# Two adaptive-norm layers mixing attention, HGRN and pooling, then PEER experts

A Trainium2 kernel in raw Bass, and a series of changes to it. Each change is traced through the code, then its result is given.

The kernel runs two layers over 256 tokens of width 1024, written as one instruction stream per engine with explicit semaphores. A prologue multiplies the conditioning vector by eight weight chunks into PSUM, and the vector engine adds each chunk onto a bias row already loaded in `ada`. Each layer then steps over eight heads: while head m is attended, scanned and mixed, the tensor engine projects head n in six units through the three PSUM banks of `B_Z`, announcing units on `s_z`, and the scalar engine evacuates them and counts on `s_zev`. A second phase routes tokens to experts, gathers rows of `peer_u` and `peer_v` by indirect DMA, and sums the `peer_v` rows in PSUM. Within the vector engine a chain semaphore, raised by `ch` and awaited by `ch.sync()`, orders dependent instructions.

## The inputs

The reference program's inputs, by name, type and shape:

~~~text
x: float32 [1, 256, 1024]
c: float32 [1, 1024]
ada_w: float32 [2, 1024, 6144]
ada_b: float32 [2, 6144]
norm_mix_g: float32 [2, 1024]
w_in: float32 [2, 1024, 11264]
diff_lambda: float32 [2, 4, 64]
diff_subln_g: float32 [2, 128]
pool_w: float32 [2, 4, 256, 256]
pool_scale: float32 [2, 1024]
hgrn_lower_bounds: float32 [2, 1024]
hgrn_norm_g: float32 [2, 128]
w_out: float32 [2, 1024, 1024]
norm_ffn_g: float32 [2, 1024]
peer_w_query: float32 [2, 1024, 2048]
peer_sub_keys: float32 [2, 2, 128, 128]
peer_u: float32 [2, 16384, 1024]
peer_v: float32 [2, 16384, 1024]
final_g: float32 [1024]
~~~

## The kernel

This version passes the check below. Parts that the changes do not touch are left out, as marked.

~~~python
import math
from contextlib import ExitStack
import concourse.bass as bass
from concourse import mybir
F32 = mybir.dt.float32
U32 = mybir.dt.uint32
U8 = mybir.dt.uint8
I32 = mybir.dt.int32
ALU = mybir.AluOpType
ACT = mybir.ActivationFunctionType
AX = mybir.AxisListType.X
P = 128
D = 1024
T = 256
NT = T // P
DEPTH = 2
KC = D // P
HEADS = 8
PAIRS = HEADS // 2
SECT = 11
AQ, AK, AV, PP, HQ, HF, HI, HG, ZA, ZP, ZR = range(SECT)
LEVELS = 7
CROSS = LEVELS
WINDOWS = (2, 4, 8, 16)
EPS = 1e-6
FLOOR = 1e-20
MASKED = -1e33
NEXP = 16384
TOPK = 16
GROUP = 4
GROUPS = TOPK // GROUP
HGROUPS = NT * GROUPS
LGROUPS = HEADS * HGROUPS
CH = 256
ADA_CHUNKS = 2 * D // CH
BLOCKS = (3, 2)
BLOCK0 = (0, 3 * HEADS)
BIG = 2.0 ** 32
LN_BIG = 32 * math.log(2.0)
B_Z = (0, 1, 2)
B_S0, B_S1, B_LA, B_LB, B_O = 3, 4, 5, 6, 7
B_Q, B_SC, B_ADA = 0, 1, (2, 3, 4, 5)
B_ACC = 4
B_WO = ((0, 1), (2, B_LB))
B_KEYS = B_S1
B_H = ((B_S0, B_LA), (B_S1, B_O))
UNITS = 6
MIX_CHAIN = tuple(150 + 2 * n for n in BLOCKS)
PEER_CHAIN = 99
def lambda_init(layer):
    return 0.8 - 0.6 * math.exp(-0.3 * layer)
def mixed(l):
    return (HEADS + 1) * l + 1
def dotted(l):
    return (LGROUPS + 1) * l + 1
def summed(l):
    return (LGROUPS + 4) * l + 4
class Chain:
    def __init__(self, eng, sem):
        self.eng, self.sem, self.base, self.n = eng, sem, 0, 0
    def __call__(self, ins):
        ins.then_inc(self.sem, 1)
        self.n += 1
    def sync(self):
        self.eng.wait_ge(self.sem, self.base + self.n)
def build(nc, x, c, ada_w, ada_b, norm_mix_g, w_in, diff_lambda, diff_subln_g, pool_w, pool_scale,
          hgrn_lower_bounds, hgrn_norm_g, w_out, norm_ffn_g, peer_w_query, peer_sub_keys,
          peer_u, peer_v, final_g, out):
    with ExitStack() as ctx:
        def sb(name, shape, dt=F32):
            return ctx.enter_context(nc.sbuf_tensor(name, shape, dt))
        def sem(name):
            return ctx.enter_context(nc.semaphore(name))
        PS = ctx.enter_context(nc.psum_tensor("PS", [P, 8, 512], F32))
        def bank(b):
            return PS[:, b, :]
# ... lines 77 to 79 left out
        ada = sb("ada", [P, 6, D])
        braw = sb("braw", [P, 2, 4, CH])
        gain = braw[:, 1].rearrange("p k n -> p (k n)")
        ones = sb("ones", [P, P])
# ... lines 84 to 87 left out
        vbuf = wbuf[1][:, 0:2 * GROUP * D].rearrange("p (b s d) -> p b s d", b=2, s=GROUP)
        ring = [sb(f"ring{j}", [P, KC * CH]) for j in range(2)]
        ringv = [r[:].rearrange("p (k n) -> p k n", k=KC) for r in ring]
        XD = ring[0][:].rearrange("p (l t) -> p l t", l=8)
        PW = 16 + T
        pt = [ring[1][:, i * 2 * PW:(i + 1) * 2 * PW].rearrange("p (h t) -> p h t", h=2) for i in range(2)]
        pooled = ring[1][:, 4 * PW:4 * PW + 2 * T].rearrange("p (h t) -> p h t", h=2)
        AT = ring[1][:, 4 * PW + 2 * T:4 * PW + 2 * T + 384].rearrange("p (b q) -> p b q", b=3)
        MSZ = 3328
        M = sb("M", [P, 2 * MSZ])
        firstv = ringv + [wbuf[1][:, i * KC * CH:(i + 1) * KC * CH].rearrange("p (k n) -> p k n", k=KC)
                          for i in range(2)]
        def mreg(j, off, n):
            return M[:, j * MSZ + off:j * MSZ + off + n]
# ... lines 102 to 123 left out
        AH = sb("AH", [P, 3, P])
# ... lines 125 to 199 left out
        s_tp = sem("s_tp")
        s_hTa, s_hTd = sem("s_hTa"), sem("s_hTd")
        s_z, s_zev = sem("s_z"), sem("s_zev")
        s_F, s_ln = sem("s_F"), sem("s_ln")
# ... lines 204 to 223 left out
        WTAIL = range(-(-2 * GROUP * D // (SECT * P)), KC)
        def brow(v, n):
            return v.rearrange("(o n) -> o n", o=1).to_broadcast([P, n])
        def block_part(l, jm, p):
            return (jm * BLOCKS[l] + p) % 2
        def block_cols(m, p):
            return m * CH if p == 2 else m * (2 * CH) + (2 * D + p * CH)
        def apart(eng):
            eng.nop(nofuse=True)
        block = ctx.enter_context(nc.Block())
        @block.sync
        def _(sp):
# ... lines 236 to 238 left out
            def load_small(l):
                sp.dma_start(lamr[:], brow(diff_lambda[l].rearrange("a n -> (a n)"), 256)).then_inc(s_small, 16)
                sp.dma_start(subg[:], brow(diff_subln_g[l], P)).then_inc(s_small, 16)
                sp.dma_start(ng[:], brow(hgrn_norm_g[l], P)).then_inc(s_small, 16)
            adaf = ada[:].rearrange("p a n -> p (a n)")
            def load_bias_row(l, lo, hi):
                sp.dma_start(adaf[0:1, lo:hi], ada_b[l:l + 1, lo:hi]).then_inc(s_bias, 16)
            def load_gain(v):
                sp.dma_start(gain, brow(v, D)).then_inc(s_gain, 16)
            def load_first(i):
                sp.dma_start(firstv[i % 4], ada_w_v[0][:, :, i * CH:(i + 1) * CH]).then_inc(s_r[i % 4], 16)
            def load_wq(l, h, j):
                sp.dma_start(ringv[j], wq_v[l][:, :, bass.ds(h * CH, CH)]).then_inc(s_r[j], 16)
            for i in range(4):
                load_first(i)
            sp.dma_start(adaf[:, 0:2 * D], brow(ada_b[0, 0:2 * D], 2 * D)).then_inc(s_bias, 16)
            sp.dma_start(xs[:], x[0].rearrange("(t p) d -> p t d", p=P)).then_inc(s_x, 16)
            for i in range(4, ADA_CHUNKS):
                sp.wait_ge(s_chunk, i - 3)
                load_first(i)
                if i == 4:
                    load_gain(norm_mix_g[0])
            load_small(0)
            for l in range(DEPTH):
                def load_w(h, j, chunks=range(KC)):
                    for k in chunks:
                        sp.dma_start(wz[j][:, k], w_in_v[l][k][:, :, bass.ds(h * P, P)]).then_inc(s_w[j], 16)
                def load_pool(g):
                    sp.dma_start(pwt[:], pool_w[l, bass.ds(g, 1), :, :].rearrange("o (h p) d -> p (o h) d", p=P)
                                 ).then_inc(s_pw, 16)
                    sp.dma_start(psc[:].rearrange("p a n -> p (a n)"),
                                 pool_scale[l:l + 1, bass.ds(g * T, T)].to_broadcast([P, T])).then_inc(s_pw, 16)
                def load_blocks(m, first=False):
                    for p in range(BLOCKS[l]):
                        b = m * BLOCKS[l] + (BLOCK0[l] + p)
                        layer = l + 1 if p == 2 else l
                        cols = m * CH if p == 2 else m * (2 * CH) + (2 * D + p * CH)
                        for s in range(2):
                            if not (first and l == 0 and p == 0):
                                sp.wait_ge(s_bused, b * 2 + (s - 1))
                            sp.dma_start(braw[:, s], ada_w_v[layer][:, 4 * s:4 * s + 4, bass.ds(cols, CH)]
                                         ).then_inc(s_b[s], 16)
                if l == 0:
# ... lines 282 to 284 left out
                else:
                    load_w(0, 0, WTAIL)
                    load_w(1, 1, WTAIL)
                    sp.wait_ge(s_dot, dotted(l - 1) + LGROUPS)
                    load_w(0, 0, range(WTAIL[0]))
                    sp.wait_ge(s_vacc, summed(l - 1) + LGROUPS)
                    load_w(1, 1, range(WTAIL[0]))
                    sp.wait_ge(s_peer, l)
                    load_bias_row(l, 2 * D, 6 * D)
                load_pool(0)
                sp.wait_ge(s_gused, 2 * l + 1)
                if l == 0:
                    load_bias_row(0, 2 * D, 6 * D)
                    sp.wait_ge(s_tok, 1)
                    load_bias_row(1, 0, 2 * D)
                load_blocks(0, True)
                with sp.Fori(1, PAIRS) as g:
                    for j in range(2):
                        sp.wait_ge(s_z, UNITS * HEADS * l + (g * 2 + (j - 1)) * UNITS)
                        load_w(g * 2 + j, j)
                        load_blocks(g * 2 + (j - 1))
                    sp.wait_ge(s_mix, g * 2 + mixed(l))
                    load_pool(g)
                sp.wait_ge(s_z, UNITS * (HEADS * l + 7))
                sp.dma_start(wo_sb, w_out[l].rearrange("(k p) n -> p k n", p=P)).then_inc(s_wo, 16)
                load_blocks(HEADS - 1)
                sp.wait_ge(s_bused, 2 * (BLOCK0[l] + HEADS * BLOCKS[l]))
# ... lines 312 to 327 left out
        def _(pool):
# ... lines 329 to 331 left out
            nc.gpsimd.affine_select(out=ident[:], in_=ident[:], compare_op=ALU.not_equal, fill=1.0, base=0,
                                    pattern=[[-1, P]], channel_multiplier=1).then_inc(s_id, 1)
            pc(nc.gpsimd.memset(ones[:], 1.0))
            pc(nc.gpsimd.memset(pb[:], 0.0))
# ... lines 336 to 345 left out
            for i in range(LEVELS):
# ... lines 347 to 355 left out
                if i < LEVELS - 1:
                    pc(last)
            last.then_inc(s_const, 1)
            pool.wait_ge(s_cstv, 1)
            for a in (0, 256):
                n = 256 if a == 0 else 128
                off = 0 if a == 0 else 128
                nc.gpsimd.affine_select(out=nd[:, a:a + n], in_=nd[:, a:a + n], compare_op=ALU.is_ge, fill=MASKED,
                                        base=P - off, pattern=[[-1, n]], channel_multiplier=1).then_inc(s_const, 1)
            def rsqrt(k, n, width, c=0):
                pool.wait_ge(s_ms, k + 1)
                apart(pool)
                pc(nc.gpsimd.tensor_scalar(rsb[:, c:c + n], ms[:, c:c + n], 1.0 / width, EPS, ALU.mult, ALU.add))
                pc.sync()
                nc.gpsimd.tensor_tensor(rs[:, c:c + n], rsb[:, c:c + n], mhalf[:, 0:n], ALU.pow).then_inc(s_rs, 1)
            NR = HEADS + 3
            for l in range(DEPTH):
# ... lines 373 to 376 left out
                def block_sums(m, jm, p, first=False):
# ... lines 378 to 397 left out
                    tt(o[0:1, :], o[0:1, :], ada[:].rearrange("p a n -> p (a n)")[0:1, bass.ds(cols, CH)], ALU.add
                       ).then_inc(s_part, 1)
                def step(m, jm, more):
                    if BLOCKS[l] == 3:
                        block_sums(m, jm, 2)
                    rsqrt(m + (NR * l + 1), 4, P)
                    if more:
                        block_sums(m + 1, 1 - jm, 0)
                        block_sums(m + 1, 1 - jm, 1)
# ... lines 407 to 419 left out
                def gather_u(h, gi):
                    t, q = gi // GROUPS, gi % GROUPS
                    if q == 0:
                        pool.wait_ge(s_route, h * NT + (2 * HEADS * l + t + 1))
                    if l or gi or not isinstance(h, int) or h:
                        pool.wait_ge(s_dot, h * HGROUPS + (dotted(l) + gi - 1))
                    apart(pool)
                    for s in range(GROUP):
                        k = q * GROUP + s
                        nc.gpsimd.indirect_dma_start(
                            out=ubuf[:, gi % 2, s, :], out_offset=None, in_=u_rows,
                            in_offset=bass.IndirectOffsetOnAxis(ap=idx[t][:, k:k + 1], axis=0)).then_inc(s_u[gi % 2], 16)
                def gather_v(h, gi):
                    t, q = gi // GROUPS, gi % GROUPS
                    pool.wait_ge(s_vacc, h * HGROUPS + (summed(l) + gi - 1))
                    apart(pool)
                    for s in range(GROUP):
                        k = q * GROUP + s
                        nc.gpsimd.indirect_dma_start(
                            out=vbuf[:, gi % 2, s, :], out_offset=None, in_=v_rows,
                            in_offset=bass.IndirectOffsetOnAxis(ap=idx[t][:, k:k + 1], axis=0)).then_inc(s_v[gi % 2], 16)
                def head(h, more):
                    for gi in range(HGROUPS):
                        if gi + 1 < HGROUPS:
                            gather_u(h, gi + 1)
                        elif more:
                            gather_u(h + 1, 0)
                        gather_v(h, gi)
# ... lines 448 to 453 left out
        def _(act):
# ... lines 455 to 457 left out
            def evac_hT(l, n, b):
                act.wait_ge(s_tp, 12 * l + 4 * n + b + 1)
                nc.scalar.activation(hT[:, 2 * b:2 * b + 2, :].rearrange("p k t -> p (k t)"), bank(b),
                                     ACT.Copy).then_inc(s_hTa, 1)
            for l in range(DEPTH):
                act.wait_ge(s_lamd, l + 1)
# ... lines 464 to 467 left out
                def unit_ready(n, u):
                    act.wait_ge(s_z, (n + H0) * UNITS + (u + 1))
# ... lines 470 to 489 left out
                def step(n, m, jm, g):
# ... lines 491 to 510 left out
                    nc.scalar.activation(xf, xf, ACT.Exp).then_inc(s_E, 1)
                    if n is not None:
                        evac(n, jn, 1)
                        if jn == 0:
# ... lines 515 to 531 left out
                for t in range(NT):
                    for i in range(2):
                        act.wait_ge(s_tp, 12 * l + 8 + 2 * t + i + 1)
                        nc.scalar.activation(hT[:, 4 * i:4 * i + 4, t * P:(t + 1) * P],
                                             bank(B_H[t][i]).rearrange("p (k n) -> p k n", k=4), ACT.Copy
                                             ).then_inc(s_hTa, 1)
                    if t == 0:
                        act.wait_ge(s_q0, l + 1)
# ... lines 540 to 544 left out
                def q_evac(h):
                    act.wait_ge(s_chunk, h + (ADA_CHUNKS + HEADS * l + 1))
                    nc.scalar.activation(qT.rearrange("p a t -> p (a t)"), bank(B_Q), ACT.Copy).then_inc(s_qev, 1)
                def route_exp(h, t):
                    act.wait_ge(s_rmx, h * NT + (2 * HEADS * l + t + 1))
                    nc.scalar.activation(ge[:], ts[:], ACT.Exp, bias=rmx[:, 0:1],
                                         accum_out=rmx[:, 1:2]).then_inc(s_rexp, 1)
                def head(h, more):
                    for gi in range(HGROUPS):
                        act.wait_ge(s_dot, h * HGROUPS + (dotted(l) + gi + 1))
                        nc.scalar.activation(gel[gi % 2][:], dots[gi % 2][:], ACT.Gelu).then_inc(s_gel, 1)
                        if gi == 2:
                            route_exp(h, 1)
                            if more:
                                q_evac(h + 1)
                        if gi == GROUPS + 2 and more:
                            route_exp(h + 1, 0)
                route_exp(0, 0)
                with act.Fori(0, HEADS - 1) as h:
                    head(h, True)
                head(HEADS - 1, False)
        @block.tensor
        def _(pe):
            mm = nc.tensor.matmul
            pe.wait_ge(s_id, 1)
            pe.wait_ge(s_par, 32)
            nc.tensor.transpose(bank(B_Q)[:, 0:24], rows24[:], ident[0:24, 0:24]).then_inc(s_colps, 1)
            pe.wait_ge(s_cb, 1)
            for n in range(ADA_CHUNKS):
                pe.wait_ge(s_r[n % 4], 16 * (n // 4 + 1))
                if n >= 4:
                    pe.wait_ge(s_adaadd, n - 3)
                for k in range(KC):
                    i = mm(bank(B_ADA[n % 4])[:, 0:CH], cb[:, k, :], firstv[n % 4][:, k, :],
                           start=(k == 0), stop=(k == KC - 1))
                i.then_inc(s_chunk, 1)
            def transpose_tok(b):
                for k in (2 * b, 2 * b + 1):
                    for t in range(NT):
                        o = (k % 2) * T + t * P
                        i = nc.tensor.transpose(bank(b)[:, o:o + P], tok[:, t, k * P:(k + 1) * P], ident[:])
                i.then_inc(s_tp, 1)
            NR = HEADS + 3
            for l in range(DEPTH):
                H0 = HEADS * l
                pe.wait_ge(s_tok, 3 * l + 1)
                for b in range(4):
                    transpose_tok(b)
                pe.wait_ge(s_hTa, 10 * l + 2)
                pe.wait_ge(s_hTd, 2 * l + 2)
                def project(n, j, u):
                    b = bank(B_Z[u % 3])
                    if u == 0:
                        pe.wait_ge(s_w[j], (n - j) * (64) + (64 * H0 + 128))
                    if not (isinstance(n, int) and n == 0 and u < 3):
                        pe.wait_ge(s_zev, (n + H0) * UNITS + (u - 2))
                    elif l:
                        pe.wait_ge(s_zev, H0 * UNITS)
                    if u < 3:
                        for i, s in enumerate(((AQ, AK), (HQ, HF), (PP,))[u]):
                            for k in range(KC):
                                ins = mm(b[:, i * T:(i + 1) * T], wz[j][:, k, s, :], hT[:, k, :],
                                         start=(k == 0), stop=(k == KC - 1))
                    elif u in (3, 4):
                        t = u - 3
                        for k in range(KC):
                            ins = mm(b, hT[:, k, t * P:(t + 1) * P], wz[j][:, k, HI:ZP + 1, :],
                                     start=(k == 0), stop=(k == KC - 1))
                    else:
                        for t in range(NT):
                            for k in range(KC):
                                ins = mm(b[:, t * 256:(t + 1) * 256], hT[:, k, t * P:(t + 1) * P],
                                         wz[j][:, k, AV:ZR + 1:ZR - AV, :], start=(k == 0), stop=(k == KC - 1))
                    ins.then_inc(s_z, 1)
                def out_proj(t, hf, chunks):
                    for k in chunks:
                        i = mm(bank(B_WO[t][hf]), hT[:, k, t * P:(t + 1) * P], wo_sb[:, k, hf * 512:(hf + 1) * 512],
                               start=(k == 0), stop=(k == KC - 1))
                    return i
                def step(n, m, jm, g):
                    jn = 1 - jm
                    one = H0 + 1
                    def block_total(p, dst):
                        pe.wait_ge(s_part, m * BLOCKS[l] + (BLOCK0[l] + p + 1))
                        mm(dst, ones[:], part[block_part(l, jm, p)], start=True, stop=True).then_inc(s_pused, 1)
                    def proj(u):
                        if n is not None:
                            project(n, jn, u)
                        elif u == 0:
                            pe.wait_ge(s_zev, UNITS * (H0 + HEADS))
                            pe.wait_ge(s_mix, mixed(l) + HEADS - 2)
                            for b in range(3):
                                transpose_tok(b)
                        elif u == 1:
                            pe.wait_ge(s_hTa, 10 * l + 5)
                            pe.wait_ge(s_wo, 16 * (l + 1))
                            out_proj(0, 0, range(KC - 2))
                            out_proj(0, 1, range(KC - 2))
                        elif u == 3:
                            out_proj(1, 0, range(KC - 2))
                    proj(0)
                    pe.wait_ge(s_ms, m + (NR * l + 1))
                    pe.wait_ge(s_zev, (m + H0) * UNITS + 1)
                    for a, b in enumerate((B_S0, B_S1)):
                        r = slice(64 * a, 64 * a + 64)
                        mm(bank(b)[:, 0:256], qk[jm][r, 0, P:T], qk[jm][r, 1, :], start=True, stop=True)
                        i = mm(bank(b)[:, 256:384], qk[jm][r, 0, 0:P], qk[jm][r, 1, 0:P], start=True, stop=True)
                    i.then_inc(s_sc, 1)
                    proj(1)
                    proj(2)
                    proj(3)
                    pe.wait_ge(s_X, m + one)
                    for lv in range(LEVELS + 1):
                        if lv == CROSS:
                            i = mm(bank(B_LB)[:, 384:512], XD[:, lv, 0:P], XD[:, lv, P:T], start=True, stop=True)
                            continue
                        b, o = (B_LA, lv * P) if lv < 4 else (B_LB, (lv - 4) * P)
                        for ck in range(2):
                            right = XD[:, lv, ck * P:(ck + 1) * P].rearrange(
                                "p (b w m) -> p b w m", w=2, m=1 << lv)[:, :, 1, :]
                            mm(bank(b)[:, o + 64 * ck:o + 64 * ck + 64], XD[:, lv, ck * P:(ck + 1) * P], right,
                               start=True, stop=True)
                    for ck in range(2):
                        i = mm(bank(B_O)[:, ck * P:(ck + 1) * P], kk[:, ck * P:(ck + 1) * P],
                               hq[jm][:, ck * P:(ck + 1) * P], start=True, stop=True)
                    i.then_inc(s_lv, 1)
                    block_total(0, bank(B_S1)[:, 256:512])
                    pe.wait_ge(s_A, m + one)
                    for b in range(3):
                        i = nc.tensor.transpose(bank(B_S0)[:, b * P:(b + 1) * P], am[:, b * P:(b + 1) * P], ident[:])
                    i.then_inc(s_atp, 1)
                    proj(4)
                    pe.wait_ge(s_at, m + one)
                    mm(bank(B_S1)[:, 0:P], AT[:, 2, :], av[jm][:, 0, :], start=True, stop=True)
                    mm(bank(B_S1)[:, P:2 * P], AT[:, 0, :], av[jm][:, 0, :], start=True, stop=False)
                    mm(bank(B_S1)[:, P:2 * P], AT[:, 1, :], av[jm][:, 1, :], start=False, stop=True
                       ).then_inc(s_avp, 1)
                    pe.wait_ge(s_AH, m + one)
                    block_total(1, bank(B_O)[:, 256:512])
                    if BLOCKS[l] == 3:
                        block_total(2, bank(B_LB)[:, 0:256])
                    mm(bank(B_O)[:, 0:P], AH[:, 0, :], vg[jm][:, 0, 0, :], start=True, stop=True)
                    mm(bank(B_O)[:, P:2 * P], AH[:, 1, :], vg[jm][:, 1, 0, :], start=True, stop=False)
                    mm(bank(B_O)[:, P:2 * P], AH[:, 2, :], vg[jm][:, 0, 0, :], start=False, stop=True
                       ).then_inc(s_op, 1)
                    if jm == 1:
                        pe.wait_ge(s_pooled, g + (PAIRS * l + 1))
                        pe.wait_ge(s_pw, g * 32 + (32 * PAIRS * l + 32))
                        for t in range(NT):
                            for hf in range(2):
                                i = mm(bank(B_LA)[:, t * T:(t + 1) * T], pooled[:, hf, t * P:(t + 1) * P],
                                       pwt[:, hf, :], start=(hf == 0), stop=(hf == 1))
                        i.then_inc(s_y, 1)
                    proj(5)
                for u in range(UNITS):
                    project(0, 0, u)
# ... lines 701 to 709 left out
                i.then_inc(s_kt, 1)
                out_proj(1, 1, range(KC - 2))
                pe.wait_ge(s_mix, mixed(l) + HEADS)
                transpose_tok(3)
                pe.wait_ge(s_hTa, 10 * l + 6)
                for t in range(NT):
                    for hf in range(2):
                        i = out_proj(t, hf, (KC - 2, KC - 1))
                    i.then_inc(s_wod, 1)
                for t in range(NT):
# ... lines 720 to 722 left out
                    for k in range(KC):
                        i = nc.tensor.transpose(bank(B_H[t][k // 4])[:, k % 4 * P:(k % 4 + 1) * P],
                                                tok[:, t, k * P:(k + 1) * P], ident[:])
                        if k % 4 == 3:
                            i.then_inc(s_tp, 1)
                    pe.wait_ge(s_hTa, 10 * l + 8 + 2 * t)
                    if t == 0:
                        pe.wait_ge(s_r[0], 16 * (ADA_CHUNKS // 4 + HEADS * l + 1))
                    for a in range(2):
                        for k in range(KC):
                            i = mm(bank(2 * t)[:, a * P:(a + 1) * P], ringv[0][:, k, a * P:(a + 1) * P],
                                   hT[:, k, t * P:(t + 1) * P], start=(k == 0), stop=(k == KC - 1))
                    i.then_inc(s_q0 if t == 0 else s_chunk, 1)
                    if t == 0:
                        pe.wait_ge(s_q0ev, l + 1)
                        pe.wait_ge(s_kte, l + 1)
                        for a in range(2):
                            i = mm(bank(B_SC)[:, a * P:(a + 1) * P], qT[:, a, 0:P], keysT[:, a, :], start=True, stop=True)
                        i.then_inc(s_psc0, 1)
                def queries(h):
                    pe.wait_ge(s_r[0], h * 16 + 16 * (ADA_CHUNKS // 4 + HEADS * l + 1))
                    for a in range(2):
                        for k in range(KC):
                            i = mm(bank(B_Q)[:, a * T:(a + 1) * T], ringv[0][:, k, a * P:(a + 1) * P], hT[:, k, :],
                                   start=(k == 0), stop=(k == KC - 1))
                    i.then_inc(s_chunk, 1)
                def key_scores(h):
                    pe.wait_ge(s_qev, h + (HEADS * l + 1))
                    pe.wait_ge(s_scfree, h + HEADS * l)
                    for t in range(NT):
                        for a in range(2):
                            o = (t * 2 + a) * P
                            i = mm(bank(B_SC)[:, o:o + P], qT[:, a, t * P:(t + 1) * P], keysT[:, a, :],
                                   start=True, stop=True)
                    i.then_inc(s_psc, 1)
                def expert_sum(h, gi, last=False):
                    t = gi // GROUPS
                    pe.wait_ge(s_diag, h * HGROUPS + (LGROUPS * l + gi + 1))
                    pe.wait_ge(s_v[gi % 2], h * (16 * HGROUPS * GROUP // 2)
                               + 64 * (LGROUPS // 2 * l + gi // 2 + 1))
                    for s in range(GROUP):
                        for hf in range(2):
                            i = mm(bank(B_ACC + 2 * t + hf), diag[:, gi % 2, s, :],
                                   vbuf[:, gi % 2, s, hf * 512:(hf + 1) * 512], start=False,
                                   stop=(last and s == GROUP - 1), skip_group_check=True)
                    i.then_inc(s_vacc, 1)
                def head(h, more):
                    for gi in range(HGROUPS):
                        if more and gi == 3:
                            key_scores(h + 1)
                        expert_sum(h, gi, not more and gi % GROUPS == GROUPS - 1)
                        if more and gi == 2:
                            queries(h + 1)
# ... lines 776 to 789 left out
        def _(dve):
            v = nc.vector
            ch = Chain(dve, s_vc)
            def copy(o, i):
                return v.tensor_copy(o, i)
            def sts(o, a, s1, s2, op0, op1):
                return v.tensor_scalar(o, a, s1, s2, op0, op1)
            def stt(o, a, s, b, op0, op1):
                return v.scalar_tensor_tensor(out=o, in0=a, scalar=s, in1=b, op0=op0, op1=op1)
            def dot(o, a, b, acc):
                return v.tensor_tensor_reduce(out=o, in0=a, in1=b, scale=1.0, scalar=0.0, op0=ALU.mult,
                                              op1=ALU.add, accum_out=acc)
            def mean_squares(tiles):
                for t in tiles:
                    i = dot(tok[:, t, :], xs[:, t, :], xs[:, t, :], ms[:, t:t + 1])
                    if t != tiles[-1]:
                        ch(i)
                i.then_inc(s_ms, 1)
# ... lines 808 to 814 left out
            dve.wait_ge(s_colps, 1)
            ch(copy(col[:], bank(B_Q)[:, 0:24]))
            ch.sync()
            ch(v.tensor_tensor(small[:, 32:40], col[:, 8:16], col[:, 16:24], ALU.max))
# ... lines 819 to 830 left out
            ch.sync()
            copy(cb, cact[:].unsqueeze(2).to_broadcast([P, KC, P])).then_inc(s_cb, 1)
            ch(v.tensor_tensor(lbp[:, 1, :], lbp[:, 0, :], lbp[:, 1, :], ALU.add))
            ch.sync()
# ... lines 835 to 841 left out
            ch(v.tensor_tensor(dlt[:], lbm[:], lbp[:], ALU.subtract))
            dve.wait_ge(s_id, 1)
            dve.wait_ge(s_const, 1)
            iscr = hT[:].rearrange("p k t -> p (k t)").bitcast(I32)
            fm = tok[:].rearrange("p t d -> p (t d)")[:, 0:LEVELS * P].rearrange("p (l n) -> p l n", l=LEVELS)
            ch(copy(lmask[:], fm))
            ch(copy(iota16[:], iscr[:, 384:400]))
            ch(copy(nd[:, 256:384], iscr[:, 128:256]))
            copy(nd[:, 0:256], iscr[:, 0:256]).then_inc(s_cstv, 1)
            ch.sync()
            for g in range(4):
                ch(sts(rc16[:, g, :], iota16[:], 1.0, float(WINDOWS[g]), ALU.add, ALU.min))
            ch.sync()
            ch(v.reciprocal(rc16[:], rc16[:]))
            def add_ada(r, b, col0):
                dve.wait_ge(s_chunk, r + 1)
                a = ada[:].rearrange("p a n -> p (a n)")[:, bass.ds(col0, CH)]
                v.tensor_tensor(a, bank(b)[:, 0:CH], a, ALU.add).then_inc(s_adaadd, 1)
            dve.wait_ge(s_bias, 16)
            for i in range(ADA_CHUNKS):
                add_ada(i, B_ADA[i % 4], i * CH)
                if i == 3:
                    dve.wait_ge(s_x, 16)
                    ch.sync()
                    mean_squares((0, 1))
            def fold_gain(n, sc):
                dve.wait_ge(s_gain, 16 * (n + 1))
                ch.sync()
                stt(ada[:, sc, :], ada[:, sc, :], 1.0, gain, ALU.add, ALU.mult).then_inc(s_gused, 1)
            def normed(n, k, sh, sc, tiles):
                dve.wait_ge(s_rs, k + 1)
                dve.wait_ge(s_gused, n + 1)
                for t in tiles:
                    ch(stt(tok[:, t, :], xs[:, t, :], rs[:, t:t + 1], ada[:, sc, :], ALU.mult, ALU.mult))
                ch.sync()
                for t in tiles:
                    i = v.tensor_tensor(tok[:, t, :], tok[:, t, :], ada[:, sh, :], ALU.add)
                    if t != tiles[-1]:
                        ch(i)
                i.then_inc(s_tok, 1)
            def evac_hT(l):
                for b in (2, 3):
                    dve.wait_ge(s_tp, 12 * l + b + 1)
                    copy(hT[:, 2 * b:2 * b + 2, :].rearrange("p k t -> p (k t)"), bank(b)).then_inc(s_hTd, 1)
            NR = HEADS + 3
            dve.wait_ge(s_const, 3)
            dve.wait_ge(s_adaadd, ADA_CHUNKS)
            for l in range(DEPTH):
                H0 = HEADS * l
# ... lines 891 to 897 left out
                if l:
                    mean_squares((0, 1))
                normed(2 * l, NR * l, 0, 1, (0, 1))
                evac_hT(l)
                def lview(a, lv, ck2=True):
                    return a.rearrange("p (b w m) -> p b w m", w=2, m=1 << lv)
                def block_out(h, p, src):
                    ch(copy(ada[:].rearrange("p a n -> p (a n)")[:, bass.ds(block_cols(h, p), CH)], src))
                def forget(h, j):
                    dve.wait_ge(s_zev, h * UNITS + (H0 * UNITS + 2))
# ... lines 908 to 918 left out
                    stt(XD[:, 0, :], XD[:, 1, :], 1.0, XD[:, 2, :], ALU.add, ALU.mult).then_inc(s_F, 1)
                def gates(h, j, g):
                    dve.wait_ge(s_zev, h * UNITS + (H0 * UNITS + 6))
                    e = e4[j].rearrange("p t a n -> p (t a n)")
                    ch(sts(e, e, 1.0, None, ALU.add, ALU.bypass))
                    ch.sync()
                    ch(v.reciprocal(e, e))
                    ch.sync()
                    if j == 0:
                        dve.wait_ge(s_pw, g * 32 + (32 * PAIRS * l + 32))
                    ch(v.tensor_tensor(spair[:, :, j, :], e4[j][:, :, 2, :],
                                       psc[:, j:j + 1, :].to_broadcast([P, 2, P]), ALU.mult))
                    ch(v.tensor_tensor(ga[:], e4[j][:, :, 1, :], subg[:].unsqueeze(1).to_broadcast([P, 2, P]), ALU.mult))
                    ch(v.tensor_tensor(gr[:], e4[j][:, :, 0, :], vg[j][:, :, 1, :], ALU.mult))
                    ch.sync()
                    ch(v.tensor_tensor(gr[:], gr[:], e4[j][:, :, 3, :], ALU.mult))
                    ch.sync()
                    ch(v.tensor_tensor(gr[:], gr[:], ng[:].unsqueeze(1).to_broadcast([P, 2, P]), ALU.mult))
                def step(h, j, g, more=True):
# ... lines 938 to 983 left out
                    ch(sts(am[:, 256:384], ssc[:, 0, 256:384], sm[:, 0:1], None, ALU.mult, ALU.bypass))
                    ch.sync()
                    ch(stt(am[:, 0:256], ssc[:, 1, 0:256], rl[:, 1:2], am[:, 0:256], ALU.mult, ALU.add))
                    stt(am[:, 256:384], ssc[:, 1, 256:384], rl[:, 0:1], am[:, 256:384], ALU.mult, ALU.add
                        ).then_inc(s_A, 1)
                    dve.wait_ge(s_E, h + one)
                    for lv in range(LEVELS):
                        dv = lview(XD[:, lv, :], lv)
                        ch(v.tensor_tensor(dv[:, :, 1, :], dv[:, :, 1, :], lview(hq[j], lv)[:, :, 1, :], ALU.mult))
                        ch(v.tensor_tensor(dv[:, :, 0, :], dv[:, :, 0, :], lview(kk[:], lv)[:, :, 0, :], ALU.mult))
                    ch(v.tensor_tensor(XD[:, CROSS, P:T], XD[:, CROSS, P:T], hq[j][:, P:T], ALU.mult))
                    v.tensor_tensor(XD[:, CROSS, 0:P], XD[:, CROSS, 0:P], kk[:, 0:P], ALU.mult).then_inc(s_X, 1)
                    gates(h, j, g)
                    dve.wait_ge(s_atp, h + one)
                    copy(AT.rearrange("p b q -> p (b q)"), bank(B_S0)[:, 0:384]).then_inc(s_at, 1)
                    dve.wait_ge(s_lv, h + one)
                    ah2 = AH[:, 0:2, :]
                    ch(v.tensor_tensor(ah2, bank(B_O)[:, 0:T].rearrange("p (c t) -> p c t", c=2),
                                       ident[:].unsqueeze(1).to_broadcast([P, 2, P]), ALU.mult))
                    ch(copy(AH[:, 2, :], bank(B_LB)[:, 384:512]))
                    ch.sync()
                    apart(dve)
                    for lv in range(LEVELS):
                        m = 1 << lv
                        b, o = (B_LA, lv * P) if lv < 4 else (B_LB, (lv - 4) * P)
                        i = v.copy_predicated(
                            out=lview(ah2.rearrange("p c t -> p (c t)"), lv)[:, :, 1, :],
                            mask=lmask[:, lv, :].rearrange("p (b m) -> p b m", m=m),
                            data=bank(b)[:, o:o + P].rearrange("p (b m) -> p b m", m=m))
                        if lv < LEVELS - 1:
                            ch(i)
                            ch.sync()
                            apart(dve)
                    i.then_inc(s_AH, 1)
                    dve.wait_ge(s_avp, h + one)
                    ch(copy(osb[:, 0:2, :].rearrange("p a n -> p (a n)"), bank(B_S1)[:, 0:T]))
                    block_out(h, 0, bank(B_S1)[:, 256:512])
                    if more:
                        forget(h + 1, 1 - j)
                    dve.wait_ge(s_op, h + one)
                    ch(copy(osb[:, 2:4, :].rearrange("p a n -> p (a n)"), bank(B_O)[:, 0:T]))
                    block_out(h, 1, bank(B_O)[:, 256:512])
                    if BLOCKS[l] == 3:
                        block_out(h, 2, bank(B_LB)[:, 0:256])
                    ch.sync()
                    for i in range(4):
                        ins = dot(am[:, 0:P], osb[:, i, :], osb[:, i, :], ms[:, i:i + 1])
# ... lines 1031 to 1061 left out
                for t in range(NT):
# ... lines 1063 to 1068 left out
                    ch.sync()
                    mean_squares((t,))
                    normed(2 * l + 1, NR * l + HEADS + 1 + t, 3, 4, (t,))
                dve.wait_ge(s_tok, 3 * l + 3)
                v.memset(dots[1][:], 0.0).then_inc(s_dot, 1)
                v.memset(diag[:, 1, GROUP - 1, :], 0.0).then_inc(s_cb, 1)
                def top8(vals, ids, src):
                    apart(dve)
                    ch(v.max(out=vals, in_=src))
                    ch.sync()
                    apart(dve)
                    ch(v.max_index(ids, vals, src))
                def top16(vals, ids, src, scratch, freed=None):
                    top8(vals[:, 0:8], ids[:, 0:8], src)
                    i = v.match_replace(out=scratch, in_to_replace=vals[:, 0:8], in_values=src, imm_value=-3.4e38)
                    if freed is None:
                        ch(i)
                        ch.sync()
                    else:
                        i.then_inc(s_scfree, 1)
                        dve.wait_ge(s_scfree, freed)
                    top8(vals[:, 8:16], ids[:, 8:16], scratch)
                def route_half(h, t, a, first=False):
                    if first:
                        dve.wait_ge(s_psc0, l + 1)
                    elif a == 0:
                        dve.wait_ge(s_psc, h + (HEADS * l + 1))
                    o = (t * 2 + a) * P
                    top16(sv[:, a, :], iu[:, a, :], bank(B_SC)[:, o:o + P], wk,
                          h + (HEADS * l + 1) if t == 1 and a == 1 else None)
# ... lines 1099 to 1122 left out
                def route_end(h, t, first=False):
                    if not first:
                        dve.wait_ge(s_vacc, h * HGROUPS + (summed(l) + (t - 1) * GROUPS))
                    sts(idx[t][:], idfl[:], float(NEXP * l), None, ALU.add, ALU.bypass).then_inc(s_route, 1)
                    dve.wait_ge(s_rexp, h * NT + (2 * HEADS * l + t + 1))
                    ch(v.reciprocal(rmx[:, 1:2], rmx[:, 1:2]))
                    ch.sync()
                    ch(sts(gate[t][:], ge[:], rmx[:, 1:2], None, ALU.mult, ALU.bypass))
                def dot_group(h, gi):
                    t = gi // GROUPS
                    dve.wait_ge(s_u[gi % 2], h * (16 * HGROUPS * GROUP // 2) + 64 * (LGROUPS // 2 * l + gi // 2 + 1))
                    for s in range(GROUP):
                        u = ubuf[:, gi % 2, s, :]
                        i = dot(u, u, tok[:, t, :], dots[gi % 2][:, s:s + 1])
                        if s < GROUP - 1:
                            ch(i)
                    i.then_inc(s_dot, 1)
                def diag_group(h, gi):
                    t, q = gi // GROUPS, gi % GROUPS
                    dve.wait_ge(s_gel, h * HGROUPS + (LGROUPS * l + gi + 1))
                    dve.wait_ge(s_vacc, h * HGROUPS + (summed(l) + gi - 1))
                    for s in range(GROUP):
                        k = q * GROUP + s
                        i = sts(diag[:, gi % 2, s, :], ident[:], gel[gi % 2][:, s:s + 1], gate[t][:, k:k + 1],
                                ALU.mult, ALU.mult)
                        if s < GROUP - 1:
                            ch(i)
                    i.then_inc(s_diag, 1)
                def head(h, more):
                    for gi in range(HGROUPS):
                        dot_group(h, gi)
# ... lines 1154 to 1191 left out
_INS = ["x", "c", "ada_w", "ada_b", "norm_mix_g", "w_in", "diff_lambda", "diff_subln_g", "pool_w", "pool_scale",
        "hgrn_lower_bounds", "hgrn_norm_g", "w_out", "norm_ffn_g", "peer_w_query", "peer_sub_keys",
        "peer_u", "peer_v", "final_g"]
def kernel(**inputs):
# ... lines 1196 to 1200 left out
    for name in _INS:
        a = np.ascontiguousarray(inputs[name])
        arrays[f"in_{name}"] = a
        args.append(nc.dram_tensor(f"in_{name}", a.shape, mybir.dt.from_np(a.dtype), kind="ExternalInput").ap())
    args.append(nc.dram_tensor("out_0", (1, T, D), F32, kind="ExternalOutput").ap())
# ... lines 1206 to 1208 left out
~~~

## The check

Each version is built for the chip and then run in the instruction-level simulator with its race detector on. The run must end, and the outputs must be finite and agree with the reference within bounds. A version can fail by a data race (a PSUM bank conflict among them), a semaphore race, a deadlock, NaN or inf, wrong values, a read of memory that it has not written, or a refusal by the build. The simulator fills memory that was never written with NaN and refuses most reads of bytes that still belong to an earlier tile.

## Change 1, to the kernel above

~~~diff
--- before.py
+++ after.py
@@ -259,6 +259,7 @@
                 if i == 4:
                     load_gain(norm_mix_g[0])
             load_small(0)
+            load_bias_row(0, 2 * D, 6 * D)
             for l in range(DEPTH):
                 def load_w(h, j, chunks=range(KC)):
                     for k in chunks:
@@ -294,7 +295,6 @@
                 load_pool(0)
                 sp.wait_ge(s_gused, 2 * l + 1)
                 if l == 0:
-                    load_bias_row(0, 2 * D, 6 * D)
                     sp.wait_ge(s_tok, 1)
                     load_bias_row(1, 0, 2 * D)
                 load_blocks(0, True)
@@ -652,7 +652,6 @@
                     i.then_inc(s_sc, 1)
                     proj(1)
                     proj(2)
-                    proj(3)
                     pe.wait_ge(s_X, m + one)
                     for lv in range(LEVELS + 1):
                         if lv == CROSS:
@@ -673,12 +672,13 @@
                     for b in range(3):
                         i = nc.tensor.transpose(bank(B_S0)[:, b * P:(b + 1) * P], am[:, b * P:(b + 1) * P], ident[:])
                     i.then_inc(s_atp, 1)
-                    proj(4)
+                    proj(3)
                     pe.wait_ge(s_at, m + one)
                     mm(bank(B_S1)[:, 0:P], AT[:, 2, :], av[jm][:, 0, :], start=True, stop=True)
                     mm(bank(B_S1)[:, P:2 * P], AT[:, 0, :], av[jm][:, 0, :], start=True, stop=False)
                     mm(bank(B_S1)[:, P:2 * P], AT[:, 1, :], av[jm][:, 1, :], start=False, stop=True
                        ).then_inc(s_avp, 1)
+                    proj(4)
                     pe.wait_ge(s_AH, m + one)
                     block_total(1, bank(B_O)[:, 256:512])
                     if BLOCKS[l] == 3:
@@ -993,7 +993,8 @@
                         ch(v.tensor_tensor(dv[:, :, 0, :], dv[:, :, 0, :], lview(kk[:], lv)[:, :, 0, :], ALU.mult))
                     ch(v.tensor_tensor(XD[:, CROSS, P:T], XD[:, CROSS, P:T], hq[j][:, P:T], ALU.mult))
                     v.tensor_tensor(XD[:, CROSS, 0:P], XD[:, CROSS, 0:P], kk[:, 0:P], ALU.mult).then_inc(s_X, 1)
-                    gates(h, j, g)
+                    if not more:
+                        gates(h, j, g)
                     dve.wait_ge(s_atp, h + one)
                     copy(AT.rearrange("p b q -> p (b q)"), bank(B_S0)[:, 0:384]).then_inc(s_at, 1)
                     dve.wait_ge(s_lv, h + one)
@@ -1015,6 +1016,8 @@
                             ch.sync()
                             apart(dve)
                     i.then_inc(s_AH, 1)
+                    if more:
+                        gates(h, j, g)
                     dve.wait_ge(s_avp, h + one)
                     ch(copy(osb[:, 0:2, :].rearrange("p a n -> p (a n)"), bank(B_S1)[:, 0:T]))
                     block_out(h, 0, bank(B_S1)[:, 256:512])
~~~

The change issues `load_bias_row(0, 2 * D, 6 * D)` before the layer loop, moves `proj(3)` and `proj(4)` later in the tensor engine's `step`, and runs `gates` after `s_AH` when `more` is set. Two things are to be checked: whether `s_bias` at 16 still proves that the row for `adaf[:, 0:2 * D]` has landed, and whether the moved projections leave no cyclic wait with the scalar engine's evacuations.

SP issues the broadcast into `adaf[:, 0:2 * D]` with 16 increments of `s_bias`. The moved call adds 16 more to the same semaphore, and the last wait ahead of it is now the loop's `sp.wait_ge(s_chunk, i - 3)` at i = 7, which asks for 4. The tensor engine raises `s_chunk` to 4 with chunks 0 to 3, and `if n >= 4:` spares those chunks any wait on `s_adaadd`. Four chunks can therefore finish while the vector engine still stands before `dve.wait_ge(s_bias, 16)`, and SP then sends the second load.

The Trainium skill's page on DMA states that a DMA's engines each add 1 as they finish, and that two DMAs in flight on one semaphore can fill each other's count. A value of 16 may thus be a mixture, and `add_ada` may use a bias that has not landed.

The moved projections keep the unit order 0 to 5; `proj(3)` asks `s_zev` for one evacuated unit, `proj(4)` for two. They run after the chunk loop and cannot order SP against the earlier wait.

Verdict: it fails with a semaphore race.

Result: the version failed with a semaphore race.

~~~text
SemaphoreRace: SP (I-72) increments semaphore 102:s_bias from 16 to 32 and is not ordered after DVE (I-5021)'s wait for it >= 16, which can be met by SP (I-58) (incremented it to 16) and also by this update: on hardware the wait may pass after either.
~~~

## Change 2, to the kernel above

~~~diff
--- before.py
+++ after.py
@@ -566,16 +566,16 @@
         @block.tensor
         def _(pe):
             mm = nc.tensor.matmul
-            pe.wait_ge(s_id, 1)
+            pe.wait_ge(s_const, 1)
             pe.wait_ge(s_par, 32)
             nc.tensor.transpose(bank(B_Q)[:, 0:24], rows24[:], ident[0:24, 0:24]).then_inc(s_colps, 1)
             pe.wait_ge(s_cb, 1)
             for n in range(ADA_CHUNKS):
                 pe.wait_ge(s_r[n % 4], 16 * (n // 4 + 1))
-                if n >= 4:
-                    pe.wait_ge(s_adaadd, n - 3)
+                if n >= 2:
+                    pe.wait_ge(s_adaadd, n - 1)
                 for k in range(KC):
-                    i = mm(bank(B_ADA[n % 4])[:, 0:CH], cb[:, k, :], firstv[n % 4][:, k, :],
+                    i = mm(bank(B_ADA[n % 2])[:, 0:CH], cb[:, k, :], firstv[n % 4][:, k, :],
                            start=(k == 0), stop=(k == KC - 1))
                 i.then_inc(s_chunk, 1)
             def transpose_tok(b):
@@ -635,13 +635,11 @@
                             pe.wait_ge(s_mix, mixed(l) + HEADS - 2)
                             for b in range(3):
                                 transpose_tok(b)
-                        elif u == 1:
-                            pe.wait_ge(s_hTa, 10 * l + 5)
-                            pe.wait_ge(s_wo, 16 * (l + 1))
-                            out_proj(0, 0, range(KC - 2))
-                            out_proj(0, 1, range(KC - 2))
-                        elif u == 3:
-                            out_proj(1, 0, range(KC - 2))
+                        elif u in (2, 3, 4):
+                            if u == 2:
+                                pe.wait_ge(s_hTa, 10 * l + 5)
+                                pe.wait_ge(s_wo, 16 * (l + 1))
+                            out_proj((u - 2) // 2, (u - 2) % 2, range(KC - 2))
                     proj(0)
                     pe.wait_ge(s_ms, m + (NR * l + 1))
                     pe.wait_ge(s_zev, (m + H0) * UNITS + 1)
~~~

The change makes the tensor engine wait on `s_const` instead of `s_id`, write the first chunks to `B_ADA[n % 2]` under a tighter `s_adaadd` wait, and spread the last step's `out_proj` calls over units 2 to 4. Two things are to be checked: whether `add_ada` reads the bank that holds its chunk, and whether each `out_proj` starts after its `s_hTa` and `s_wo` waits.

`B_ADA` is `(2, 3, 4, 5)`. The tensor engine now writes chunk n to `B_ADA[n % 2]`, so the eight chunks alternate between banks 2 and 3. The vector engine's loop is unchanged: `add_ada(i, B_ADA[i % 4], i * CH)`. Chunks 0 and 1 agree, in banks 2 and 3. For chunk 2 the tensor engine waits for `s_adaadd` at 1, writes bank 2 and raises `s_chunk` to 3. `add_ada` passes `dve.wait_ge(s_chunk, r + 1)` with r = 2 and reads `bank(b)[:, 0:CH]` in bank 4.

The tensor engine's writes up to there are the `rows24` transpose into bank 0 (`B_Q`) and chunks in banks 2 and 3, so, by the printed lines, those 256 columns of bank 4 have not been written yet. On a chip they would hold an earlier kernel's data, or zeros in a fresh process, and the modulation would be wrong.

The `out_proj` calls come at u = 2, 3 and 4 with arguments (0, 0), (0, 1) and (1, 0). The waits on `s_hTa` and `s_wo` stand at u = 2, ahead of all three in the stream. That place holds; the bank mismatch comes long before it.

Verdict: it reads memory that it has not written, or goes out of bounds.

Result: the version read memory that it had not written, or went out of bounds.

~~~text
RuntimeError: Attempt to read data for psum tensor PS (id: 1) accessed memory that's uninitialized
~~~

## Change 3, to the kernel above

This one passes the check and is taken as given; later changes start from it.

~~~diff
--- before.py
+++ after.py
@@ -39,7 +39,7 @@
 LN_BIG = 32 * math.log(2.0)
 B_Z = (0, 1, 2)
 B_S0, B_S1, B_LA, B_LB, B_O = 3, 4, 5, 6, 7
-B_Q, B_SC, B_ADA = 0, 1, (2, 3, 4, 5)
+B_Q, B_SC, B_ADA = 0, 1, (2, 3)
 B_ACC = 4
 B_WO = ((0, 1), (2, B_LB))
 B_KEYS = B_S1
@@ -259,6 +259,7 @@
                 if i == 4:
                     load_gain(norm_mix_g[0])
             load_small(0)
+            load_bias_row(0, 2 * D, 6 * D)
             for l in range(DEPTH):
                 def load_w(h, j, chunks=range(KC)):
                     for k in chunks:
@@ -294,7 +295,6 @@
                 load_pool(0)
                 sp.wait_ge(s_gused, 2 * l + 1)
                 if l == 0:
-                    load_bias_row(0, 2 * D, 6 * D)
                     sp.wait_ge(s_tok, 1)
                     load_bias_row(1, 0, 2 * D)
                 load_blocks(0, True)
@@ -572,10 +572,10 @@
             pe.wait_ge(s_cb, 1)
             for n in range(ADA_CHUNKS):
                 pe.wait_ge(s_r[n % 4], 16 * (n // 4 + 1))
-                if n >= 4:
-                    pe.wait_ge(s_adaadd, n - 3)
+                if n >= 2:
+                    pe.wait_ge(s_adaadd, n - 1)
                 for k in range(KC):
-                    i = mm(bank(B_ADA[n % 4])[:, 0:CH], cb[:, k, :], firstv[n % 4][:, k, :],
+                    i = mm(bank(B_ADA[n % 2])[:, 0:CH], cb[:, k, :], firstv[n % 4][:, k, :],
                            start=(k == 0), stop=(k == KC - 1))
                 i.then_inc(s_chunk, 1)
             def transpose_tok(b):
@@ -652,7 +652,6 @@
                     i.then_inc(s_sc, 1)
                     proj(1)
                     proj(2)
-                    proj(3)
                     pe.wait_ge(s_X, m + one)
                     for lv in range(LEVELS + 1):
                         if lv == CROSS:
@@ -673,12 +672,13 @@
                     for b in range(3):
                         i = nc.tensor.transpose(bank(B_S0)[:, b * P:(b + 1) * P], am[:, b * P:(b + 1) * P], ident[:])
                     i.then_inc(s_atp, 1)
-                    proj(4)
+                    proj(3)
                     pe.wait_ge(s_at, m + one)
                     mm(bank(B_S1)[:, 0:P], AT[:, 2, :], av[jm][:, 0, :], start=True, stop=True)
                     mm(bank(B_S1)[:, P:2 * P], AT[:, 0, :], av[jm][:, 0, :], start=True, stop=False)
                     mm(bank(B_S1)[:, P:2 * P], AT[:, 1, :], av[jm][:, 1, :], start=False, stop=True
                        ).then_inc(s_avp, 1)
+                    proj(4)
                     pe.wait_ge(s_AH, m + one)
                     block_total(1, bank(B_O)[:, 256:512])
                     if BLOCKS[l] == 3:
@@ -853,17 +853,16 @@
                 ch(sts(rc16[:, g, :], iota16[:], 1.0, float(WINDOWS[g]), ALU.add, ALU.min))
             ch.sync()
             ch(v.reciprocal(rc16[:], rc16[:]))
+            dve.wait_ge(s_x, 16)
+            ch.sync()
+            mean_squares((0, 1))
             def add_ada(r, b, col0):
                 dve.wait_ge(s_chunk, r + 1)
                 a = ada[:].rearrange("p a n -> p (a n)")[:, bass.ds(col0, CH)]
                 v.tensor_tensor(a, bank(b)[:, 0:CH], a, ALU.add).then_inc(s_adaadd, 1)
             dve.wait_ge(s_bias, 16)
             for i in range(ADA_CHUNKS):
-                add_ada(i, B_ADA[i % 4], i * CH)
-                if i == 3:
-                    dve.wait_ge(s_x, 16)
-                    ch.sync()
-                    mean_squares((0, 1))
+                add_ada(i, B_ADA[i % 2], i * CH)
             def fold_gain(n, sc):
                 dve.wait_ge(s_gain, 16 * (n + 1))
                 ch.sync()
~~~

## Change 4, on top of change 3

~~~diff
--- before.py
+++ after.py
@@ -992,7 +992,8 @@
                         ch(v.tensor_tensor(dv[:, :, 0, :], dv[:, :, 0, :], lview(kk[:], lv)[:, :, 0, :], ALU.mult))
                     ch(v.tensor_tensor(XD[:, CROSS, P:T], XD[:, CROSS, P:T], hq[j][:, P:T], ALU.mult))
                     v.tensor_tensor(XD[:, CROSS, 0:P], XD[:, CROSS, 0:P], kk[:, 0:P], ALU.mult).then_inc(s_X, 1)
-                    gates(h, j, g)
+                    if not more:
+                        gates(h, j, g)
                     dve.wait_ge(s_atp, h + one)
                     copy(AT.rearrange("p b q -> p (b q)"), bank(B_S0)[:, 0:384]).then_inc(s_at, 1)
                     dve.wait_ge(s_lv, h + one)
@@ -1014,6 +1015,8 @@
                             ch.sync()
                             apart(dve)
                     i.then_inc(s_AH, 1)
+                    if more:
+                        gates(h, j, g)
                     dve.wait_ge(s_avp, h + one)
                     ch(copy(osb[:, 0:2, :].rearrange("p a n -> p (a n)"), bank(B_S1)[:, 0:T]))
                     block_out(h, 0, bank(B_S1)[:, 256:512])
~~~

The change runs `gates(h, j, g)` after the `s_AH` increment when `more` is set, and leaves it before the `s_atp` wait otherwise. Two things are to be checked: whether `gates` at its later place still reads `e4[j]` and `vg[j]` before the next evacuations overwrite them, and whether `spair`, `ga` and `gr` are complete, with the `s_vc` chain count unchanged, before their readers.

`gates` for head h reads `e4[j]` and `vg[j]`; step h evacuates head h + 1 into the other index. Index j is refilled by head h + 2 in step h + 1. Units 0 to 2 carry `AQ`, `AK`, `HQ`, `HF` and `PP`; the value and gate columns come with units 3 to 5. In the version it starts from, `proj(3)` follows `pe.wait_ge(s_A, m + one)`. The vector engine raises `s_A` for head h + 1 in its next step, after the `ch.sync()` ahead of the four `dot` calls of step h. That sync covers every `gates` instruction, so the reads are finished.

Exactly one branch calls `gates`, with seven `ch` increments either way, so the `s_vc` total is unchanged. The lines crossed, from the `s_atp` wait to the `s_AH` increment, touch `AT` and `AH`, never `spair`, `ga` or `gr`. Whatever follows the new place also followed the old one, and the same `ch.sync()` completes all three. The waits in `gates` merely come later and hold back fewer increments, so no cycle is added.

Verdict: it passes the check.

Result: the version passed the check.
